# Feed-forward tail: the last two hidden blocks share one PSUM accumulation, with new homes for their activations and second-layer weights, a reordered pool layout and a reworked hand-over to the next norm

A Trainium2 kernel in Tile, reviewed for correctness before it was run.

## The reference

~~~python
import math
import jax, jax.numpy as jnp
from jax import lax
import numpy as np
D_MODEL = 1024
BATCH = 1
SEQ = 1024
DEPTH = 2
CHUNK = 64
N_MIXERS = 2
N_S5 = (DEPTH + 1) // 2
N_GLA = DEPTH // 2
S5_GROUP = 16
S5_GROUPS = D_MODEL // S5_GROUP
S5_STATE = 64
DT_MIN = 1e-3
DT_MAX = 1e-1
GLA_HEADS = 4
GLA_QK = D_MODEL // 2
GLA_DK = GLA_QK // GLA_HEADS
GLA_DV = D_MODEL // GLA_HEADS
GLA_GATE_RANK = 16
GLA_GATE_TAU = 16.0
GLA_IN = 2 * GLA_QK + D_MODEL + GLA_GATE_RANK + D_MODEL
D_FF = 4 * D_MODEL
EPS = 1e-6
kernel_name = "chunk_causal_s5_gla_hybrid"
def rmsnorm(x, g):
    xf = x.astype(jnp.float32)
    y = xf * lax.rsqrt(jnp.mean(xf * xf, axis=-1, keepdims=True) + EPS) * g.astype(jnp.float32)
    return y.astype(x.dtype)
def modulate(h, shift, scale):
    return h * (1.0 + scale[:, None, :]) + shift[:, None, :]
def s5_mixer(u, a_re, a_im, log_dt, b_re, b_im, c_re, c_im, d_skip, w_glu):
    bsz, seq, _ = u.shape
    f32 = jnp.float32
    uf = u.astype(f32).reshape(bsz, seq, S5_GROUPS, S5_GROUP)
    dt = jnp.exp(log_dt.astype(f32))[:, None]
    ar = a_re.astype(f32)
    ai = a_im.astype(f32)
    mag = jnp.exp(ar * dt)
    ph = ai * dt
    lb_re = mag * jnp.cos(ph)
    lb_im = mag * jnp.sin(ph)
    den = ar * ar + ai * ai
    nr = lb_re - 1.0
    ni = lb_im
    f_re = (nr * ar + ni * ai) / den
    f_im = (ni * ar - nr * ai) / den
    br = b_re.astype(f32)
    bi = b_im.astype(f32)
    bb_re = f_re[..., None] * br - f_im[..., None] * bi
    bb_im = f_re[..., None] * bi + f_im[..., None] * br
    bu_re = jnp.einsum('blgh,gph->blgp', uf, bb_re)
    bu_im = jnp.einsum('blgh,gph->blgp', uf, bb_im)
    la_re = jnp.broadcast_to(lb_re, bu_re.shape)
    la_im = jnp.broadcast_to(lb_im, bu_im.shape)
    def combine(left, right):
        a1r, a1i, b1r, b1i = left
        a2r, a2i, b2r, b2i = right
        return (a2r * a1r - a2i * a1i,
                a2r * a1i + a2i * a1r,
                a2r * b1r - a2i * b1i + b2r,
                a2r * b1i + a2i * b1r + b2i)
    _, _, xr, xi = lax.associative_scan(combine, (la_re, la_im, bu_re, bu_im), axis=1)
    y = (jnp.einsum('blgp,ghp->blgh', xr, c_re.astype(f32))
         - jnp.einsum('blgp,ghp->blgh', xi, c_im.astype(f32))
         + d_skip.astype(f32).reshape(S5_GROUPS, S5_GROUP) * uf)
    z = jax.nn.gelu(y.reshape(bsz, seq, D_MODEL)).astype(u.dtype)
    val, gate = jnp.split(z @ w_glu, 2, axis=-1)
    return val * jax.nn.sigmoid(gate)
def gla_mixer(h, w_in, w_gate2, b_gate, g_norm, w_out):
    bsz, seq, _ = h.shape
    n = seq // CHUNK
    f32 = jnp.float32
    proj = h @ w_in
    q, k, v, glr, r = jnp.split(
        proj, [GLA_QK, 2 * GLA_QK, 2 * GLA_QK + D_MODEL, 2 * GLA_QK + D_MODEL + GLA_GATE_RANK], axis=-1)
    log_a = jax.nn.log_sigmoid((glr @ w_gate2 + b_gate).astype(f32)) / GLA_GATE_TAU
    def heads(t, dh):
        return t.reshape(bsz, n, CHUNK, GLA_HEADS, dh).transpose(0, 3, 1, 2, 4).astype(f32)
    q = heads(q, GLA_DK) * (GLA_DK ** -0.5)
    k = heads(k, GLA_DK)
    v = heads(v, GLA_DV)
    gc = jnp.cumsum(heads(log_a, GLA_DK), axis=3)
    g_end = gc[:, :, :, -1:, :]
    k_dec = k * jnp.exp(g_end - gc)
    scores = jnp.einsum('bhncd,bhnsd->bhncs', q, k_dec)
    o_intra = jnp.einsum('bhncs,bhnse->bhnce', scores, v)
    kv = jnp.einsum('bhnsd,bhnse->bhnde', k_dec, v)
    decay = jnp.exp(g_end[:, :, :, 0, :])
    def step(state, inp):
        kv_c, dec_c = inp
        return dec_c[..., None] * state + kv_c, state
    s0 = jnp.zeros((bsz, GLA_HEADS, GLA_DK, GLA_DV), f32)
    _, s_prev = lax.scan(step, s0, (kv.transpose(2, 0, 1, 3, 4), decay.transpose(2, 0, 1, 3)))
    s_prev = s_prev.transpose(1, 2, 0, 3, 4)
    o_inter = jnp.einsum('bhncd,bhnde->bhnce', q * jnp.exp(g_end), s_prev)
    o = o_intra + o_inter
    o = o * lax.rsqrt(jnp.mean(o * o, axis=-1, keepdims=True) + EPS)
    o = o.transpose(0, 2, 3, 1, 4).reshape(bsz, seq, D_MODEL) * g_norm.astype(f32)
    o = o.astype(h.dtype) * jax.nn.silu(r)
    return o @ w_out
def sqrelu_mlp(h, w1, w2):
    a = jax.nn.relu(h @ w1)
    return (a * a) @ w2
def setup_inputs(seed: int = 0) -> dict:
    key = jax.random.key(seed)
    ks = jax.random.split(key, 24)
    f32 = jnp.float32
    nrm = lambda k, shape, s: jax.random.normal(k, shape, f32) * s
    x = jax.random.normal(ks[0], (BATCH, SEQ, D_MODEL), f32)
    c = jax.random.normal(ks[1], (BATCH, D_MODEL), f32)
    w_ada = nrm(ks[2], (DEPTH, D_MODEL, 6 * D_MODEL), 0.5 * D_MODEL ** -0.5)
    b_ada = nrm(ks[3], (DEPTH, 6 * D_MODEL), 0.02)
    norm_mix = 1.0 + nrm(ks[4], (DEPTH, D_MODEL), 0.02)
    norm_mlp = 1.0 + nrm(ks[5], (DEPTH, D_MODEL), 0.02)
    n_idx = jnp.arange(S5_STATE, dtype=f32)
    s5_a_re = -0.5 * jnp.exp(nrm(ks[6], (N_S5, S5_GROUPS, S5_STATE), 0.05))
    s5_a_im = math.pi * n_idx + nrm(ks[7], (N_S5, S5_GROUPS, S5_STATE), 0.05)
    s5_log_dt = jax.random.uniform(ks[8], (N_S5, S5_GROUPS), f32, math.log(DT_MIN), math.log(DT_MAX))
    s5_b_re = nrm(ks[9], (N_S5, S5_GROUPS, S5_STATE, S5_GROUP), (2.0 * S5_GROUP) ** -0.5)
    s5_b_im = nrm(ks[10], (N_S5, S5_GROUPS, S5_STATE, S5_GROUP), (2.0 * S5_GROUP) ** -0.5)
    s5_c_re = nrm(ks[11], (N_S5, S5_GROUPS, S5_GROUP, S5_STATE), S5_STATE ** -0.5)
    s5_c_im = nrm(ks[12], (N_S5, S5_GROUPS, S5_GROUP, S5_STATE), S5_STATE ** -0.5)
    s5_d = nrm(ks[13], (N_S5, D_MODEL), 1.0)
    s5_w_glu = nrm(ks[14], (N_S5, D_MODEL, 2 * D_MODEL), D_MODEL ** -0.5)
    gla_w_in = nrm(ks[15], (N_GLA, D_MODEL, GLA_IN), D_MODEL ** -0.5)
    gla_w_gate2 = nrm(ks[16], (N_GLA, GLA_GATE_RANK, GLA_QK), GLA_GATE_RANK ** -0.5)
    gla_b_gate = nrm(ks[17], (N_GLA, GLA_QK), 0.1)
    gla_g_norm = 1.0 + nrm(ks[18], (N_GLA, D_MODEL), 0.02)
    gla_w_out = nrm(ks[19], (N_GLA, D_MODEL, D_MODEL), D_MODEL ** -0.5)
    w_ff1 = nrm(ks[20], (DEPTH, D_MODEL, D_FF), D_MODEL ** -0.5)
    w_ff2 = nrm(ks[21], (DEPTH, D_FF, D_MODEL), D_FF ** -0.5)
    norm_final = 1.0 + nrm(ks[22], (D_MODEL,), 0.02)
    return {"x": x, "c": c, "w_ada": w_ada, "b_ada": b_ada, "norm_mix": norm_mix, "norm_mlp": norm_mlp,
            "s5_a_re": s5_a_re, "s5_a_im": s5_a_im, "s5_log_dt": s5_log_dt, "s5_b_re": s5_b_re,
            "s5_b_im": s5_b_im, "s5_c_re": s5_c_re, "s5_c_im": s5_c_im, "s5_d": s5_d, "s5_w_glu": s5_w_glu,
            "gla_w_in": gla_w_in, "gla_w_gate2": gla_w_gate2, "gla_b_gate": gla_b_gate,
            "gla_g_norm": gla_g_norm, "gla_w_out": gla_w_out, "w_ff1": w_ff1, "w_ff2": w_ff2,
            "norm_final": norm_final}
def reference(x, c, w_ada, b_ada, norm_mix, norm_mlp, s5_a_re, s5_a_im, s5_log_dt, s5_b_re, s5_b_im,
              s5_c_re, s5_c_im, s5_d, s5_w_glu, gla_w_in, gla_w_gate2, gla_b_gate, gla_g_norm, gla_w_out,
              w_ff1, w_ff2, norm_final):
    cs = jax.nn.silu(c)
    for i in range(DEPTH):
        mod = cs @ w_ada[i] + b_ada[i]
        sh1, sc1, gt1, sh2, sc2, gt2 = jnp.split(mod, 6, axis=-1)
        h = modulate(rmsnorm(x, norm_mix[i]), sh1, sc1)
        j = i // N_MIXERS
        if i % N_MIXERS == 0:
            y = s5_mixer(h, s5_a_re[j], s5_a_im[j], s5_log_dt[j], s5_b_re[j], s5_b_im[j],
                         s5_c_re[j], s5_c_im[j], s5_d[j], s5_w_glu[j])
        else:
            y = gla_mixer(h, gla_w_in[j], gla_w_gate2[j], gla_b_gate[j], gla_g_norm[j], gla_w_out[j])
        x = x + gt1[:, None, :] * y
        h = modulate(rmsnorm(x, norm_mlp[i]), sh2, sc2)
        x = x + gt2[:, None, :] * sqrelu_mlp(h, w_ff1[i], w_ff2[i])
    return rmsnorm(x, norm_final)
_drawn_inputs = setup_inputs
def setup_inputs(seed=0):
    import zlib
    import numpy as np
    out = dict(_drawn_inputs(seed))
    spreads = {}
    factors = {'norm_mix': 7.059,
     'norm_mlp': 4.412,
     's5_a_re': 64.0,
     's5_a_im': 36.528,
     's5_log_dt': 43.376,
     's5_b_re': 47.888,
     's5_b_im': 49.816,
     's5_c_re': 50.512,
     's5_c_im': 51.216,
     'gla_b_gate': 5.653,
     'gla_g_norm': 25.322,
     'norm_final': 7.931}
    for name, (base, spread) in spreads.items():
        noise = np.random.default_rng([zlib.crc32(name.encode()), seed]).standard_normal(out[name].shape)
        drawn = base * np.exp(spread * noise) if base else spread * noise
        out[name] = __import__('jax').numpy.asarray(drawn.astype(out[name].dtype))
    for name, factor in factors.items():
        out[name] = (out[name] * factor).astype(out[name].dtype)
    return out
~~~

## The kernel before

This version passed the check below.

Parts that the change does not touch are left out, as marked.

~~~python
import math
from contextlib import ExitStack, nullcontext
import concourse.bass as bass
import concourse.tile as tile
from concourse import mybir
from concourse.masks import make_identity
from concourse._compat import with_exitstack
F32 = mybir.dt.float32
F32R = mybir.dt.float32r
I32 = mybir.dt.int32
AF = mybir.ActivationFunctionType
ALU = mybir.AluOpType
PSUM = bass.MemoryType.PSUM
DRAM = bass.MemoryType.DRAM
P = 128
L = 1024
D = 1024
KT = D // P
NT = L // P
FF = 4096
TAU = 8
WCOL = 1056
MAGIC = 12582912.0
EPS = 1e-6
PI = math.pi
TWO_PI = 6.283185
# ... lines 27 to 30 left out
INV_A = _split12(INV2PI)
INV_B = _split12(INV2PI - INV_A)
INV_C = INV2PI - INV_A - INV_B
@with_exitstack
def trunk_kernel(ctx, tc, x, c, w_ada, b_ada, norm_mix, norm_mlp, s5_a_re, s5_a_im, s5_log_dt, s5_b_re, s5_b_im,
                 s5_c_re, s5_c_im, s5_d, s5_w_glu, gla_w_in, gla_w_gate2, gla_b_gate, gla_g_norm, gla_w_out,
                 w_ff1, w_ff2, norm_final, out):
    nc = tc.nc
    V, S, G, T = nc.vector, nc.scalar, nc.gpsimd, nc.tensor
    cp = ctx.enter_context(tc.tile_pool(name="cp", bufs=1))
    dp = ctx.enter_context(tc.tile_pool(name="dp", bufs=1, space=DRAM))
    ps = ctx.enter_context(tc.tile_pool(name="ps", bufs=1, space=PSUM))
    wp = ctx.enter_context(tc.tile_pool(name="wp", bufs=1))
    def tt(out, a, b, op, e=None):
        (e or V).tensor_tensor(out=out, in0=a, in1=b, op=op)
    def stt(out, a, s, b, op0, op1):
        V.scalar_tensor_tensor(out=out, in0=a, scalar=s, in1=b, op0=op0, op1=op1)
    def ts(out, a, s1, op0, s2=None, op1=None, e=None):
        kw = {} if op1 is None else {"op1": op1}
        (e or V).tensor_scalar(out=out, in0=a, scalar1=s1, scalar2=s2, op0=op0, **kw)
    def act(out, a, f, **kw):
        S.activation(out=out, in_=a, func=f, **kw)
    def f32(ap):
        return ap.bitcast(F32)
    def bank(tag="mm"):
        return ps.tile([P, 512], F32, tag=tag, name=tag, bufs={"mm": 6, "tp": 2}[tag])
    def stg():
        return pools["st"].tile([P, WCOL], F32, tag="stg", name="stg", bufs=3)
    def stage(src, view=None):
        t = stg()[:, :1024]
        nc.sync.dma_start(out=t if view is None else view(t), in_=src)
        return t
    WSEQ = (["wa"] * 4 + ["mp"] * 5 + ["wa"] * 7 + ["wa"] * 3 + ["wr"] * 3 + ["wa"] * 5 + ["wb"] + ["wa"] * 4 +
            ["wb"] + ["wa"] * 7 + ["wo"] * 2 + ["wa"] * 6)
    def wpair():
        pool = WSEQ.pop(0)
        nb = {"wa": 4, "mp": 5, "wb": 1, "wr": 3, "wo": 2}[pool]
        return [pools[pool].tile([P, WCOL], F32R, tag=t, name=t, bufs=nb) for t in ("wh", "wl")]
    def wsplit(src, view=None, n=1024):
        if src is None:
            s = stg()
            for v, p in view:
                nc.sync.dma_start(out=v(s[:, :n]), in_=p)
            view = None
        else:
            s = stage(src, view)
        h, l = wpair()
        split(h[:, :n], l[:, :n], s[:, :n])
        return (h, l) if view is None else (view(h[:, :n]), view(l[:, :n]))
    def split(h, l, s, e=None):
        act(h, s, AF.Copy)
        tt(l, s, f32(h), ALU.subtract, e)
    def wk():
        return wp.tile([P, 1024], F32, tag="wk", name="wk", bufs=3)
    def row(src, tag="row", bufs=3, pool="ww"):
        t = pools[pool].tile([P, 1024], F32, tag=tag, name="row", bufs=bufs)
        nc.sync.dma_start(out=t, in_=src.to_broadcast([P, 1024]))
        return t
    pools = {}
    def openp(name, side):
        pools[name] = tc.alloc_tile_pool(name=name, bufs=1, side=side, reuse_waits="tile")
        return pools[name]
    def close(*names):
        for n in names:
            pools[n].release()
    zp = openp("zp", "right")
    spb = openp("spb", "right")
    openp("st", "left")
    sp = openp("sp", "left")
    ident = cp.tile([P, P], F32, name="ident")
    make_identity(nc, ident)
    def const(v, name):
        t = cp.tile([P, 1], F32, name=name)
        G.memset(t, v)
        return t
    k_half = cp.tile([P, 8], F32, name="k_half")
    G.memset(k_half, -0.5)
    k_pi2 = const(PI / 2, "k_pi2")
    def rstd_of(ss, n, r=None):
        r = r if r is not None else wp.tile(list(ss.shape), F32, tag="rs", name="rs", bufs=4)
# ... lines 111 to 113 left out
    def rms(xt, junk):
        ss = wp.tile([P, 1], F32, tag="ss", name="ss", bufs=4)
        act(junk, xt, AF.Square, accum_out=ss)
        return rstd_of(ss, D)
    scales = {(1, 1): norm_mix[1:2, :], (0, 4): norm_mlp[0:1, :], (1, 4): norm_mlp[1:2, :]}
    modr = [[dp.tile([1, D], F32, name=f"mod{i}_{j}") for j in range(6)] for i in range(2)]
    crow = sp.tile([KT, P], F32, name="crow")
    nc.sync.dma_start(out=crow, in_=c.rearrange("o (k p) -> (o k) p", p=P))
    ct_ps = bank("tp")
    T.transpose(ct_ps[:, :KT], crow, ident[:KT, :KT])
    csil = cp.tile([P, KT], F32, name="csil")
    act(csil, ct_ps[:, :KT], AF.Silu)
    csb = sp.tile([P, KT, 32], F32, name="csb")
    V.tensor_copy(out=csb, in_=csil.unsqueeze(2).to_broadcast([P, KT, 32]))
    ones = cp.tile([P, 32], F32, name="ones")
    G.memset(ones, 1.0)
    def ada_sum(l, j):
        acc = pools["ww"].tile([P, 1024], F32, tag="nrow", name="adacc", bufs=1)
# ... lines 132 to 138 left out
    def ada_row(l, j, acc):
        bt = wk()[:64, :512]
        for q in range(2):
            nc.sync.dma_start(out=bt[32 * q:32 * q + 32, :],
                              in_=b_ada[l:l + 1, 1024 * j + 512 * q:1024 * j + 512 * q + 512].to_broadcast([32, 512]))
        pst = bank()
        for q in range(2):
            T.matmul(pst[32 * q:32 * q + 32, :], ones, acc[:, 512 * q:512 * (q + 1)], start=True, stop=True)
        tt(bt, pst[:64, :], bt, ALU.add)
        if (l, j) in scales:
            n = pools["ww"].tile([P, 1024], F32, tag="nrow", name="nrow", bufs=1)[:64, :512]
            for q in range(2):
                nc.sync.dma_start(out=n[32 * q:32 * q + 32, :],
                                  in_=scales[l, j][:, 512 * q:512 * q + 512].to_broadcast([32, 512]))
            stt(bt, bt, 1.0, n, ALU.add, ALU.mult)
        for q in range(2):
            nc.sync.dma_start(out=modr[l][j][:, 512 * q:512 * q + 512], in_=bt[32 * q:32 * q + 1, :])
    def norm_T(h, xt, g, sh, evac, order=(0, 1), e=G):
        r = rms(xt, h)
        stt(h, xt, r, g, ALU.mult, ALU.mult)
        tt(h, h, sh, ALU.add, e)
        for q in order:
            pt = bank("tp")
            for k in range(4):
                ins = T.transpose(pt[:, P * k:P * k + P], h[:, P * (4 * q + k):P * (4 * q + k + 1)], ident)
            evac(q, pt.rearrange("p (k t) -> p k t", k=4))
        return ins.ins
    def mm3(pst, ah, al, bh, bl, first, last, **kw):
        T.matmul(pst, ah, bh, start=first, stop=False, **kw)
        T.matmul(pst, ah, bl, start=False, stop=False, **kw)
        return T.matmul(pst, al, bh, start=False, stop=last, **kw)
    x0 = x[0].rearrange("(c t) d -> c t d", t=TAU)
    def big():
        return wp.tile([P, NT, D], F32, tag="big", name="big", bufs=1)
    xb = big()
    NG2 = 32
    NB = 3
    NU = 3
    NE = 4
    prow = sp.tile([96, P], F32, name="prow")
    nc.sync.dma_start(out=prow[0:32, :], in_=s5_a_re[0].rearrange("(q r) p -> q (r p)", r=2))
    nc.sync.dma_start(out=prow[32:64, :], in_=s5_a_im[0].rearrange("(q r) p -> q (r p)", r=2))
    ldt = sp.tile([96, 2], F32, name="ldt")
    nc.sync.dma_start(out=ldt[64:96, :], in_=s5_log_dt[0:1, :].rearrange("o (q r) -> (o q) r", r=2))
    V.tensor_copy(out=prow[64:96, :].rearrange("q (r p) -> q r p", r=2),
                  in_=ldt[64:96, :].unsqueeze(2).to_broadcast([32, 2, 64]))
    drow = sp.tile([8, P], F32, name="drow")
    nc.sync.dma_start(out=drow, in_=s5_d[0:1, :].rearrange("o (b d) -> (o b) d", d=P))
    TbR = spb.tile([P, NB, 8, P], F32, name="Tb")
    XR = spb.tile([P, 2, 2, 4, P], F32, name="X")
    bcs = []
    for e, sb, sc in ((XR.rearrange("p a i q k -> p (a i q k)"), s5_b_re, s5_c_re),
                      (TbR[:, 0:2].rearrange("p a g k -> p (a g k)"), s5_b_im, s5_c_im)):
        cv = e[32:64, :].rearrange("q (h r p) -> q h r p", r=2, h=16)
        bcs.append((e[0:32, :].rearrange("q (x h) -> q h x", h=16), cv.rearrange("q h r p -> q h (r p)")))
        nc.sync.dma_start(out=e[0:32, :], in_=sb[0].rearrange("(q r) p h -> q (r p h)", r=2))
        for r in range(2):
            nc.sync.dma_start(out=cv[:, :, r, :], in_=sc[0].rearrange("(q r) h p -> q r h p", r=2)[:, r])
    arow = sp.tile([24, P], F32, name="arow")
    nc.sync.dma_start(out=arow[0:16, :], in_=b_ada[0:1, 0:2048].rearrange("o (b d) -> (o b) d", d=P))
    nc.sync.dma_start(out=arow[16:24, :], in_=norm_mix[0:1, :].rearrange("o (b d) -> (o b) d", d=P))
    for t in range(TAU):
        nc.sync.dma_start(out=xb[:, 7 - t, :], in_=x0[:, t, :])
    ada_w = {}
    n = 0
    for g in range(4):
        for kh in range(2):
            for i in range(2):
                if n < 3:
                    w = spb.tile([P, 8, P], F32, tag="U", name="U", bufs=NU).rearrange("p g k -> p (g k)")
                elif n < 10:
                    tg, nb = ("LBT", NB) if n < 6 else ("E", NE)
                    w = spb.tile([P, 2, 4, P], F32, tag=tg, name=tg, bufs=nb).rearrange("p i q k -> p (i q k)")
                else:
                    w = zp.tile([P, 1024], F32, tag="pz", name="wada", bufs=9)
# ... lines 214 to 220 left out
    par = sp.tile([P, 3, NG2], F32, name="par")
    act(par, pt[:, :96].rearrange("p (a q) -> p a q", a=3), AF.Copy)
    ar, ai, ld = par[:, 0, :], par[:, 1, :], par[:, 2, :]
    BT = sp.tile([P, NG2, 2, 16], F32, name="BT")
    CT = sp.tile([P, NG2, 2, 16], F32, name="CT")
# ... lines 226 to 233 left out
    R8 = spb.tile([P, 2, 4, P], F32, name="R8")
    G.memset(R8[:, :, :, 0:1], 0.0)
    KsR = sp.tile([P, 2, 2, 240], F32, name="Ks")
    G.memset(KsR[:, :, :, 0:112], 0.0)
    dexp = sp.tile([8, 2, 4, 32], F32, name="dexp")
    G.memset(dexp, 0.0)
    dcol = sp.tile([P, 2, 8], F32, name="dcol")
# ... lines 241 to 245 left out
    mask = sp.tile([P, 16], F32, name="mask")
    V.tensor_reduce(out=mask, in_=ident.rearrange("k (q x) -> k x q", q=4)[:, 0:16, :], op=ALU.add,
                    axis=mybir.AxisListType.X)
    skip = sp.tile([P, 2, 8, 16], F32, name="skip")
    tt(skip, dcol.unsqueeze(3).to_broadcast([P, 2, 8, 16]), mask.unsqueeze(1).unsqueeze(2).to_broadcast([P, 2, 8, 16]),
       ALU.mult, G)
    kd = dp.tile([8, 32, 8, 240], F32, name="kd")
    n_s = [0]
    def small(shape, dt=F32):
        n_s[0] += 1
        return sp.tile(shape, dt, name=f"s{n_s[0]}")
# ... lines 257 to 292 left out
    m8 = spb.tile(sh1, F32, name="m8")
# ... lines 294 to 354 left out
    def tmp(tag="tmp"):
        return (spb if tag == "tmp" else sp).tile([P, 512], F32, tag=tag, name=tag, bufs=6 if tag == "tmp" else 3)
    def cmul(orr, oi, a_r, a_i, b_r, b_i, view, e=None, tag="tmp"):
        for o, p, q, op, eng in ((orr, b_r, b_i, ALU.subtract, (e or (V, V))[0]), (oi, b_i, b_r, ALU.add, (e or (V, V))[1])):
            t0, t1 = view(tmp(tag)), view(tmp(tag))
# ... lines 360 to 370 left out
    BB = sp.tile([P, NG2, 3, 16], F32, name="BB")
# ... lines 372 to 410 left out
    def rotation(b, how):
        sh = [P, 4, 8, 16]
        rt = zp.tile([P, 2, 512], F32, tag="pz", name="rot", bufs=9)
# ... lines 414 to 429 left out
    ENG = {"g": G, "v": V}
# ... lines 431 to 463 left out
    def feed(b, how):
# ... lines 465 to 479 left out
        U = spb.tile([P, 8, P], F32, tag="U", name="U", bufs=NU)
# ... lines 481 to 488 left out
    def tab_e(b, how):
        qs = slice(4 * b, 4 * b + 4)
        sh = [P, 4, 8, 16]
        E = spb.tile([P, 2, 4, P], F32, tag="E", name="E", bufs=NE)
# ... lines 493 to 508 left out
    def tab_lb(b, how):
# ... lines 510 to 513 left out
        LB = stg()[:, :1024].rearrange("p (i q k) -> p i q k", i=2, q=4)
# ... lines 515 to 528 left out
        LBT = spb.tile([P, 2, 4, P], F32, tag="LBT", name="LBT", bufs=NB)
# ... lines 530 to 555 left out
    def states(b, how):
        qs = slice(4 * b, 4 * b + 4)
        R = R8[:, b % 2]
        act(R[:, :, 1:], m8[:, qs].unsqueeze(2).to_broadcast([P, 4, 127]), AF.Copy)
        yield
        U, LBT = UU[b], LT[b]
# ... lines 562 to 571 left out
        W = spb.tile([P, 2, 512], F32, tag="W", name="W", bufs=1)
# ... lines 573 to 585 left out
        X = XR[:, b % 2]
# ... lines 587 to 598 left out
    def output(b, how):
# ... lines 600 to 606 left out
        X, E = XX[b], EE[b]
# ... lines 608 to 615 left out
        z = zp.tile([P, 8, P], F32, tag="pz", name="z", bufs=9)
# ... lines 617 to 625 left out
    def rstd_steps():
        ts(rs, ss, 1.0 / D, ALU.mult, EPS, ALU.add)
        yield
        tt(rs, rs, k_half, ALU.pow, G)
    def square(t):
        act(wk(), xb[:, t, :], AF.Square, accum_out=ss[:, t:t + 1])
    def glu_weights(j, k2s=range(4)):
# ... lines 633 to 676 left out
    def hT():
        return [pools["hp"].tile([P, NT, KT, P], F32R, tag="hT", name="hT", bufs=2) for _ in range(2)]
# ... lines 679 to 685 left out
    def wset(src):
# ... lines 687 to 690 left out
        return [(w[kt // 2][0][:, kt % 2, :], w[kt // 2][1][:, kt % 2, :]) for kt in range(KT)]
    def tok_mm(pst, hT_, t, w, cs=slice(None)):
        hh, hl = (hT_[i][:, t] for i in range(2))
        for kt in range(KT):
            mm3(pst, hh[:, kt, :], hl[:, kt, :], w[kt][0][:, cs], w[kt][1][:, cs], kt == 0, kt == KT - 1)
    def winograd(nk, slot, sink, after=None):
        U = [bank() for _ in range(4)]
        V = []
        for i, (chain, start, th, dh, first) in enumerate((
# ... lines 700 to 709 left out
            for t in range(4):
                sink(4 * th + t, dh, chain[t], first)
    def quadrants(A, W, e, tiles):
        A11, A12, A21, A22 = A
        W11, W12, W21, W22 = W
# ... lines 715 to 737 left out
    xs1 = dp.tile([L, D], F32, name="xs1")
    def put(hT_, t):
        def evac(q, src):
            ks = slice(4 * q, 4 * q + 4)
            split(hT_[0][:, t, ks, :], hT_[1][:, t, ks, :], src)
        return evac
    def first_half(side):
        br = openp("br", side)
        return [[br.tile([P, 4, 512], F32R, name=f"{n}{q + 1}1") for n in "hl"] for q in range(2)]
    def second_half(side):
        return openp("rw", side).tile([P, 2, 4, 512], F32, name="raw")
    def put_block(R, t, xv, g, sh, e=V):
        tk = slice(P * (t % 4), P * (t % 4) + P)
        def evac(q, src):
            if t < 4:
                split(R[q][0][:, :, tk], R[q][1][:, :, tk], src)
            elif q:
                act(R[2][:, 1, :, tk], src, AF.Copy)
            else:
                tt(R[2][:, 0, :, tk], src, R[2][:, 1, :, tk], ALU.subtract)
        return norm_T(stg()[:, :1024], xv, g, sh, evac, (0, 1) if t < 4 else (1, 0), e)
    def put_natural(hT_, t):
        def evac(q, src):
            ks = slice(4 * q, 4 * q + 4)
            v = [hT_[i].rearrange("p T k (c t) -> p t k T c", t=TAU)[:, t, ks] for i in range(2)]
            split(v[0], v[1], src.rearrange("p k (T c) -> p k T c", c=16))
        return evac
    ztrans(0)
    ztrans(1)
    held = [pools["ww"].tile([P, 1024], F32, tag="row", name="held", bufs=3) for _ in range(2)]
    def gated(t, js, u):
        tt(u, u, gt1[:, js], ALU.mult)
        xv = xb[:, 7 - t, js]
        tt(xv, xv, u, ALU.add)
    ADA = [(0, 2), (1, 0), (0, 3), (0, 4), (0, 5), (1, 1), (1, 2), (1, 3), (1, 4), (1, 5)]
    for j in range(4):
        if j > 0:
            wg = glu_weights(j)
        js = slice(256 * j, 256 * j + 256)
        for t in range(NT):
            pst = bank()
            tok_mm(pst, zT, t, wg)
            if j == 0:
                if t + 2 < NT:
                    ztrans(t + 2)
                sg = held[t // 4][:, 256 * (t % 4):256 * (t % 4) + 256]
            else:
                sg = pools["ww"].tile([P, 256], F32, tag="sg", name="sg", bufs=3)
# ... lines 786 to 793 left out
            if j == 3:
                xv = xb[:, 7 - t, :]
                put_block(R, t, xv, g2, sh2)
        if j == 0:
            zp.release()
            openp("mp", "right")
            gt1 = row(modr[0][2])
            for t in range(NT):
                gated(t, js, held[t // 4][:, 256 * (t % 4):256 * (t % 4) + 256])
        if j == 2:
            g2 = row(modr[0][4])
            sh2 = row(modr[0][3])
            pools["mp"].release()
            R = first_half("right") + [second_half("right")]
    close("hp", "ww", "wa", "st")
    NFB = FF // (2 * P)
    def mlp(i, R, xt, lay, keep, turn, finish):
        op = {}
        for n, side, tags in lay:
            openp(n, side)
            for tg in tags:
                op[tg] = pools[n].tile([P, 4, 512], F32R, name=tg) if tg != "gt2" else row(modr[i][5], "gt2", 1, n)
        gt2 = op["gt2"]
        B11, B21, r12, r22 = R[0], R[1], R[2][:, 0], R[2][:, 1]
        B22, T1, T2, T3 = ((op["h" + k], op["l" + k]) for k in ("22", "1", "2", "3"))
        def rot(tag, shape, n, dt=F32R):
            return pools[tag].tile(shape, dt, tag=tag, name=tag, bufs=n)
        def load_a(b):
            R01 = []
            for k in range(2):
                r = wk().rearrange("p (k i f) -> p k i f", k=4, i=2)
                nc.sync.dma_start(out=r.rearrange("p k i f -> p k (i f)"),
                                  in_=w_ff1[i].rearrange("(k p) f -> p k f", p=P)[:, 4 * k:4 * k + 4,
                                                                                 256 * b:256 * b + 256])
                R01.append(r)
            r0, r1 = R01
            s = wk().rearrange("p (k i f) -> p k i f", k=4, i=2)
# ... lines 831 to 837 left out
            for r in (r0, r1, s):
                h, l = (rot("rg", [P, 4, 2, P], 7) for _ in range(2))
                split(h, l, r)
                parts += [(h[:, :, k], l[:, :, k]) for k in range(2)]
            if b > 0:
                tt(r1[:, :, 0], r1[:, :, 0], s[:, :, 1], ALU.subtract, G)
                d = rot("rg", [P, 2, 4, P], 7)
                split(d[:, 0], d[:, 1], r1[:, :, 0])
                parts.append((d[:, 0], d[:, 1]))
            return parts
        def load_w2(f):
            r = wk()
            nc.sync.dma_start(out=r, in_=w_ff2[i, P * f:P * f + P, :])
            tt(r, r, gt2, ALU.mult, G)
            h, l = (rot("w2", [P, 1024], 4) for _ in range(2))
            split(h, l, r)
            return h, l
        def prod(pst, a, b, first, last):
            for k in range(4):
                mm3(pst, a[0][:, k], a[1][:, k], b[0][:, k, :], b[1][:, k, :], first and k == 0, last and k == 3,
                    skip_group_check=True)
        def activate(a2, c, sq, e=V):
            if c is sq:
                stt(sq, c, 0.0, c, ALU.max, ALU.mult)
            else:
                act(sq, c, AF.Relu)
                stt(sq, c, 0.0, sq, ALU.max, ALU.mult)
            split(a2[:, :512], a2[:, 512:], sq, e)
        A = load_a(0)
        for t in range(4):
            tk = slice(P * t, P * t + P)
            for (h, l), r in ((B22, r22), (T3, r12)):
                split(h[:, :, tk], l[:, :, tk], r[:, :, tk])
        def sums():
            halves = [(slice(None), slice(2 * k, 2 * k + 2)) for k in range(2)]
            for s in halves:
                tt(r12[s], f32(B11[0])[s], r12[s], ALU.subtract)
                tt(r12[s], r12[s], f32(B11[1])[s], ALU.add)
                split(T2[0][s], T2[1][s], r12[s])
            for s in halves:
                tt(r22[s], r22[s], r12[s], ALU.subtract)
                split(T1[0][s], T1[1][s], r22[s])
            r4 = [wk().rearrange("p (k t) -> p k t", k=2) for _ in halves]
            for s, r in zip(halves, r4):
                tt(r, f32(B21[0])[s], r12[s], ALU.subtract)
                tt(r, r, f32(B21[1])[s], ALU.add)
            close("rw")
            pt = openp("pt", lay[0][1] == "left" and "right" or "left")
            T4 = [pt.tile([P, 4, 512], F32R, name=n) for n in ("h4", "l4")]
            for s, r in zip(halves, r4):
                split(T4[0][s], T4[1][s], r)
            return T4
        def squares(A, X, w_hook=None):
            A11, S3, A12, A22, S1, S2, S4 = A
            U, G7, H2 = bank(), bank(), bank()
            (s1, s6), (q, s7) = X[0][0], X[1][0]
            done = X[0][1], X[1][1]
            hook = w_hook or (lambda k: None)
            prod(U, A11, B11, True, True)
            act(s1, U, AF.Copy)
            prod(G7, S3, T3, True, True)
            act(s7, G7, AF.Copy)
            hook(0)
            prod(U, S2, T2, False, True)
            act(s6, U, AF.Copy)
            prod(H2, A12, B21, True, True)
# ... lines 904 to 911 left out
            done[1](1, s7, s7)
            prod(U, S4, B22, False, True)
            done[1](0, U, q)
        def square(c, sq):
            if c is sq:
                stt(sq, c, 0.0, c, ALU.max, ALU.mult)
            else:
                act(sq, c, AF.Relu)
                stt(sq, c, 0.0, sq, ALU.max, ALU.mult)
        def plain(b, A):
            last = b == NFB - 1
            a2 = [[rot("a2", [P, 1024], 4) for hf in range(2)] for f in range(2)]
            w2 = []
            if b == 0:
                A11, A21, A12, A22, S5, S1 = A
                tmp = {0: rot("rg", [P, 1024], 7, F32)}
                for f, hf, p0, p1 in ((0, 0, (A11, B11), (A12, B21)), (1, 0, (A21, B11), (A22, B21)),
                                      (0, 1, (S5, B22), (A11, T3)), (1, 1, (S1, B22), (A21, T3))):
                    if not hf:
                        w2.append(load_w2(f))
                    elif not f:
                        tmp[1] = wk()
                    pst = bank()
                    prod(pst, *p0, True, False)
                    prod(pst, *p1, False, True)
                    activate(a2[f][hf], pst, tmp[hf][:, 512 * f:512 * f + 512])
            else:
                X = []
                for hf in range(2):
                    w_ = wk()
                    X.append(((w_[:, :512], w_[:, 512:]), lambda f, c, sq, hf=hf: activate(a2[f][hf], c, sq)))
                squares(A, X, lambda k: w2.append(load_w2(2 * b + k)))
            if last:
                for n, *_ in lay[:keep - 1:-1]:
                    pools[n].release()
                turn()
            else:
                A = load_a(b + 1)
            def ff2(t):
                tk = slice(P * (t % 4), P * (t % 4) + P)
                tl = slice(512 + P * (t % 4), 512 + P * (t % 4) + P)
                pst = [bank(), bank()]
                for f in range(2):
                    a = a2[f][t // 4]
                    for dh in range(2):
                        ds_ = slice(512 * dh, 512 * dh + 512)
                        mm3(pst[dh], a[:, tk], a[:, tl], w2[f][0][:, ds_], w2[f][1][:, ds_], f == 0, f == 1)
                for dh in range(2):
                    ds_ = slice(512 * dh, 512 * dh + 512)
                    tt(xt(t)[:, ds_], pst[dh], xt(t)[:, ds_], ALU.add)
                if last:
                    finish(t, xt(t))
            for t in range(NT):
                ff2(t)
            return A
        def pair(b, A):
            W = []
            for k in range(2):
                for dh in range(2):
                    r = rot("w2", [P, 2, 512], 4, F32)
                    ds_ = slice(512 * dh, 512 * dh + 512)
                    nc.sync.dma_start(out=r, in_=w_ff2[i, 256 * (b + k):256 * (b + k) + 256, ds_].rearrange(
                        "(k p) d -> p k d", p=P))
                    tt(r, r, gt2[:, ds_].unsqueeze(1).to_broadcast([P, 2, 512]), ALU.mult, G)
                    W.append(r)
            Q = []
            for k in range(2):
                X = [rot("a2", [P, 2, 512], 4, F32) for _ in range(2)]
                squares(A, [((x_[:, 0], x_[:, 1]), lambda f, c, sq: square(c, sq)) for x_ in X])
                Q += X
                if k == 0:
                    A = load_a(b + 1)
            Q[1], Q[2] = Q[2], Q[1]
            def sink(t, dh, pst, first):
                y = xt(t)[:, 512 * dh:512 * dh + 512]
                tt(y, pst, y, ALU.add)
            cut = lambda v: [v[:, k] for k in range(2)]
            winograd(2, quadrants([cut(v) for v in Q], [cut(v) for v in W], G,
                                  lambda: [rot("rg", [P, 1024], 7) for _ in range(2)]), sink)
            return load_a(b + 2)
        A = plain(0, A)
        T4 = sums()
        for b in range(1, NFB - 1):
            A = plain(b, A)
        plain(NFB - 1, A)
    hG = []
    rows1 = {}
    wq = []
    def qweights(f):
        src = gla_w_in[0].rearrange("(k p) f -> p k f", p=P)[:, :, P * f:P * f + P]
        view = lambda a: a.rearrange("p (k f) -> p k f", k=KT)
        if f == 3:
            wq.append(wsplit(src, view))
            return
        h, l = (v[:, :1024] for v in wpair())
        r = wk()
        nc.sync.dma_start(out=view(r), in_=src)
        split(h, l, r, G)
        wq.append((view(h), view(l)))
    def turn0():
        close("pt", "br")
        for n in ("hp", "ww", "wa"):
            openp(n, "right")
        hG.append(hT())
        rows1["g"] = row(modr[1][1])
        rows1["s"] = row(modr[1][0])
        openp("nk", "right")
    def fin0(t, xv):
        nc.sync.dma_start(out=xs1.rearrange("(c t) d -> c t d", t=TAU)[:, t, :], in_=xv)
        norm_T(pools["nk"].tile([P, 1024], F32, tag="nk", name="nk", bufs=4), xv, rows1["g"], rows1["s"], put_natural(hG[0], t))
        if 1 <= t < 4:
            qweights(t - 1)
    lay = (("w2", ()), ("a2", ()), ("py", ("l1", "h1")), ("g", ("gt2",)), ("px", ("h2", "l2")), ("rg", ()),
           ("pl", ("l22", "h22", "h3", "l3")))
    mlp(0, R, lambda t: xb[:, 7 - t, :], [(n, "left", t) for n, t in lay], 2, turn0, fin0)
    close("a2", "w2")
    hG = hG[0]
    close("nk")
    openp("st", "right")
    mq = openp("mq", "left")
    NH = 4
    qT = mq.tile([P, NH, L], F32, name="qT")
    w_in = gla_w_in[0]
    def queries(f, hf=None, ph=None):
        w = wq[f]
        n = 512 if ph is None else 256
        pst = bank()
        for kt in range(KT):
            hv = [hG[i][:, :, kt, :] for i in range(2)]
            qo = qT[:, f, :]
            if ph is None:
                hv = [v[:, 4 * hf:4 * hf + 4] for v in hv]
                qo = qo[:, 512 * hf:512 * hf + 512]
            else:
                hv = [v.rearrange("p T (c t) -> p T c t", t=TAU)[:, :, :, ph:ph + 2] for v in hv]
                qo = qo.rearrange("p (c t) -> p c t", t=TAU)[:, :, ph:ph + 2]
            mm3(pst[:, :n], w[0][:, kt, :], w[1][:, kt, :], hv[0], hv[1], kt == 0, kt == KT - 1)
        act(qo, pst[:, :n] if ph is None else pst[:, :n].rearrange("p (c t) -> p c t", t=2), AF.Copy,
            scale=float(P) ** -0.5)
    for ph in range(0, TAU, 2):
        queries(0, ph=ph)
    for hf in range(2):
        for f in (1, 2):
            queries(f, hf)
    vo = big()
    openp("wr", "left")
    vacc = []
    for j in range(2):
        wv = wset(w_in[:, 1024 + 512 * j:1536 + 512 * j])
        for t in range(NT):
            if t == 0:
                vacc.append(ada_sum(*ADA[0]))
            pst = bank()
            tok_mm(pst, hG, t, wv)
            act(vo[:, t, 512 * j:512 * j + 512], pst, AF.Copy)
            if t == 6:
                ada_row(*ADA.pop(0), vacc.pop())
    close("wr")
    openp("wb", "right")
    mp = openp("mp", "left")
    wkk = []
    for k2 in range(4):
        parts = []
        for j in range(2):
            for o, n, c0 in ((0, 256, 512 + 256 * j), (256, 8, 2048 + 8 * j)):
                parts.append((lambda a, o=o, n=n, j=j: a.rearrange("p (k m) -> p k m", k=2)[:, :, 264 * j + o:264 * j + o + n],
                              w_in[2 * k2 * P:2 * k2 * P + 2 * P, c0:c0 + n].rearrange("(k p) n -> p k n", p=P)))
        h, l = wsplit(None, parts, 1056)
        wkk += [(h[:, 528 * k:528 * k + 528], l[:, 528 * k:528 * k + 528]) for k in range(2)]
    qweights(3)
# ... lines 1082 to 1086 left out
    m1 = mp.tile([P, P], F32R, name="m1")
    act(m1, mi[:, :P], AF.Copy)
    ind = mp.tile([P, 32], F32, name="ind")
# ... lines 1090 to 1098 left out
    w2a = mp.tile([96, 512], F32R, name="w2a")
# ... lines 1100 to 1104 left out
    kz = [mp.tile([P, 512], F32, name=f"kz{i}") for i in range(2)]
    kcs = pools["ww"].tile([P, 1024], F32, tag="nrow", name="kcs", bufs=1)
    kcs = [kcs[:, :512], kcs[:, 512:], mp.tile([P, 512], F32, name="kcs2")]
    gls = [mp.tile([P, 3, 32], F32, name=f"gl{i}") for i in range(2)]
# ... lines 1109 to 1117 left out
    def ranks(t):
        pt = bank("tp")
        T.transpose(pt[:96, :P], gls[t % 2].rearrange("p a x -> p (a x)"), ident)
        gT = gTs[t] = mp.tile([96, P], F32R, tag="gT", name="gT", bufs=2)
        act(gT, pt[:96, :P], AF.Copy)
        tt(gT[64:96, :], pt[64:96, :P], f32(gT[64:96, :]), ALU.subtract)
    def gate(t):
# ... lines 1125 to 1131 left out
        er = e1s[t] = pools["ww"].tile([P, 2, 512], F32R, tag="row", name="er", bufs=3)
# ... lines 1133 to 1136 left out
        ge = ges[t] = mp.tile([P, P], F32, tag="ge", name="ge", bufs=2)
        V.tensor_copy(out=ge, in_=gp[:, :P])
    def decay(t):
# ... lines 1140 to 1147 left out
        dec = decs[t] = mp.tile([P, NH, 2], F32, tag="dec", name="dec", bufs=3)
# ... lines 1149 to 1151 left out
    def states(t):
# ... lines 1153 to 1163 left out
        for c2 in range(2):
            S_new = mp.tile([P, NH, 256], F32, tag="S", name="S", bufs=2)
# ... lines 1166 to 1174 left out
    def attend(t, Sc):
# ... lines 1176 to 1181 left out
        ssq = wp.tile([P, NH], F32, tag="ss4", name="ss4", bufs=2)
        for h in range(NH):
            o_h = op[h // 2][:, 256 * (h % 2):256 * (h % 2) + 256]
            act(pools["ww"].tile([P, 256], F32, tag="sg", name="sg", bufs=3), o_h, AF.Square, accum_out=ssq[:, h:h + 1])
# ... lines 1186 to 1200 left out
    ORD = "k00 k01 r0 k11 k10 g0 r1 k20 d0 q0 k21 r2 g1 q1 s0 g2 d1 k30 k31 a0 k40 r3 d2 s1 g3 k41 k50 a1 r4 s2 d3 k51 g4 a2 r5 s3 d4 g5 k60 k61 a3 r6 s4 d5 g6 k70 k71 a4 s5 r7 d6 g7 d7 o00 a5 o01 s6 o02 o03 a6 o04 o06 s7 o05 a7 x0 y0 o07"
# ... lines 1202 to 1227 left out
    R = first_half("left")
# ... lines 1229 to 1248 left out
    KS, KR = 0, 4
# ... lines 1250 to 1257 left out
    wo = wout(0)
    otrans(NT - 1)
    g2 = row(modr[1][4])
    sh2 = row(modr[1][3])
    xa = big()
    for t in range(NT):
        nc.sync.dma_start(out=xa[:, t, :], in_=xs1[P * t:P * t + P, :])
    for j in range(2):
        if j:
            wo = wout(1)
            close("wo")
            R.append(second_half("left"))
        for t in range(NT):
            pst = bank()
            tok_mm(pst, hG, t, wo)
            y = xa[:, t, 512 * j:512 * j + 512]
            tt(y, pst, y, ALU.add)
            if j:
                put_block(R, t, xa[:, t, :], g2, sh2)
    close("st", "wa", "ww", "hp")
    rowf = {}
    def turn1():
        rowf["n"] = row(norm_final.unsqueeze(0), "gt2", 1, "g")
    def fin1(t, xv):
        o = pools["rg"].tile([P, 1024], F32, tag="rg", name="o", bufs=7)
        if t < 6:
            r = rms(xv, o)
            if t % 2 == 0:
                act(o, xv, AF.Copy, scale=r)
                tt(o, o, rowf["n"], ALU.mult, G)
            else:
                stt(o, xv, r, rowf["n"], ALU.mult, ALU.mult)
            nc.sync.dma_start(out=out[0, P * t:P * t + P, :], in_=o)
            return
        hv = [slice(512 * k, 512 * k + 512) for k in range(2)]
        ss = wp.tile([P, 2], F32, tag="ss2", name="ss2", bufs=2)
        for k, s in enumerate(hv):
            act(o[:, s], xv[:, s], AF.Square, accum_out=ss[:, k:k + 1])
        r = wp.tile([P, 1], F32, tag="rs", name="rs", bufs=4)
        tt(r, ss[:, 0:1], ss[:, 1:2], ALU.add)
        rstd_of(r, D, r)
        for k, s in enumerate(hv):
            if k:
                act(o[:, s], xv[:, s], AF.Copy, scale=r)
                tt(o[:, s], o[:, s], rowf["n"][:, s], ALU.mult)
            else:
                stt(o[:, s], xv[:, s], r, rowf["n"][:, s], ALU.mult, ALU.mult)
            nc.sync.dma_start(out=out[0, P * t:P * t + P, s], in_=o[:, s])
    lay = [(n, "right", t) for n, t in lay[::-1]]
    mlp(1, R, lambda t: xa[:, t, :], lay, len(lay), turn1, fin1)
    close(*(n for n, *_ in lay[::-1]), "pt", "br")
_INS = ['x', 'c', 'w_ada', 'b_ada', 'norm_mix', 'norm_mlp', 's5_a_re', 's5_a_im', 's5_log_dt', 's5_b_re', 's5_b_im',
        's5_c_re', 's5_c_im', 's5_d', 's5_w_glu', 'gla_w_in', 'gla_w_gate2', 'gla_b_gate', 'gla_g_norm', 'gla_w_out',
        'w_ff1', 'w_ff2', 'norm_final']
_OUTS = [((1, 1024, 1024), 'float32')]
def kernel(**inputs):
    import numpy as _np
    import concourse.bacc as _bacc
    import concourse.tile as _tile
# ... lines 1317 to 1320 left out
    for name in _INS:
# ... lines 1322 to 1325 left out
        args.append(nc.dram_tensor(f"in_{name}_dram", a.shape, _mybir.dt.from_np(a.dtype), kind="ExternalInput").ap())
    for i, (shape, dtype) in enumerate(_OUTS):
        dt = _mybir.dt.from_np(_np.dtype(dtype))
        args.append(nc.dram_tensor(f"out_{i}_dram", shape, dt, kind="ExternalOutput").ap())
    with _tile.TileContext(nc, schedule_with_timeline_sim=True) as tc:
        trunk_kernel(tc, *args)
    r = _run(nc, [arrays], core_ids=[0])
    got = tuple(r.results[0][f"out_{i}_dram"] for i in range(len(_OUTS)))
    return got[0]
~~~

## The change

The last two hidden blocks of each MLP now run their second matmul as one accumulation over four 128-row slices, so the residual is read and added once instead of twice. The final block's squared activations go into the space of `T2`, which is dead by then. Its raw second-layer weights wait in work tiles until `home()` gives them split buffers, from `wa` in layer 0 and from `rg` in layer 1. To pay for the space, the layer-0 finish normalises seven of the eight residual tiles in place after saving them to `xs1`, so `nk` shrinks to one tile; some multiplies and adds move from GpSimd to VectorE, and the unused `pair` path goes away.

~~~diff
--- before.py
+++ after.py
@@ -59,9 +59,9 @@
     def stage(src, view=None):
         t = stg()[:, :1024]
         nc.sync.dma_start(out=t if view is None else view(t), in_=src)
         return t
-    WSEQ = (["wa"] * 4 + ["mp"] * 5 + ["wa"] * 7 + ["wa"] * 3 + ["wr"] * 3 + ["wa"] * 5 + ["wb"] + ["wa"] * 4 +
+    WSEQ = (["wa"] * 4 + ["mp"] * 5 + ["wa"] * 7 + ["wa"] * 5 + ["wr"] * 3 + ["wa"] * 5 + ["wb"] + ["wa"] * 4 +
             ["wb"] + ["wa"] * 7 + ["wo"] * 2 + ["wa"] * 6)
     def wpair():
         pool = WSEQ.pop(0)
         nb = {"wa": 4, "mp": 5, "wb": 1, "wr": 3, "wo": 2}[pool]
@@ -152,9 +152,9 @@
                                   in_=scales[l, j][:, 512 * q:512 * q + 512].to_broadcast([32, 512]))
             stt(bt, bt, 1.0, n, ALU.add, ALU.mult)
         for q in range(2):
             nc.sync.dma_start(out=modr[l][j][:, 512 * q:512 * q + 512], in_=bt[32 * q:32 * q + 1, :])
-    def norm_T(h, xt, g, sh, evac, order=(0, 1), e=G):
+    def norm_T(h, xt, g, sh, evac, order=(0, 1), e=V):
         r = rms(xt, h)
         stt(h, xt, r, g, ALU.mult, ALU.mult)
         tt(h, h, sh, ALU.add, e)
         for q in order:
@@ -806,9 +806,9 @@
             pools["mp"].release()
             R = first_half("right") + [second_half("right")]
     close("hp", "ww", "wa", "st")
     NFB = FF // (2 * P)
-    def mlp(i, R, xt, lay, keep, turn, finish):
+    def mlp(i, R, xt, lay, keep, home, turn, finish):
         op = {}
         for n, side, tags in lay:
             openp(n, side)
             for tg in tags:
@@ -844,12 +844,15 @@
                 d = rot("rg", [P, 2, 4, P], 7)
                 split(d[:, 0], d[:, 1], r1[:, :, 0])
                 parts.append((d[:, 0], d[:, 1]))
             return parts
-        def load_w2(f):
+        def raw_w2(f):
             r = wk()
             nc.sync.dma_start(out=r, in_=w_ff2[i, P * f:P * f + P, :])
-            tt(r, r, gt2, ALU.mult, G)
+            tt(r, r, gt2, ALU.mult, V if f >= FF // P - 2 else G)
+            return r
+        def load_w2(f):
+            r = raw_w2(f)
             h, l = (rot("w2", [P, 1024], 4) for _ in range(2))
             split(h, l, r)
             return h, l
         def prod(pst, a, b, first, last):
@@ -917,11 +920,14 @@
                 stt(sq, c, 0.0, c, ALU.max, ALU.mult)
             else:
                 act(sq, c, AF.Relu)
                 stt(sq, c, 0.0, sq, ALU.max, ALU.mult)
-        def plain(b, A):
+        def plain(b, A, held=None):
             last = b == NFB - 1
-            a2 = [[rot("a2", [P, 1024], 4) for hf in range(2)] for f in range(2)]
+            if last:
+                a2 = [[v.rearrange("p (x k) t -> p x (k t)", x=2)[:, hf] for hf in range(2)] for v in T2]
+            else:
+                a2 = [[rot("a2", [P, 1024], 4) for hf in range(2)] for f in range(2)]
             w2 = []
             if b == 0:
                 A11, A21, A12, A22, S5, S1 = A
                 tmp = {0: rot("rg", [P, 1024], 7, F32)}
@@ -939,62 +945,55 @@
                 X = []
                 for hf in range(2):
                     w_ = wk()
                     X.append(((w_[:, :512], w_[:, 512:]), lambda f, c, sq, hf=hf: activate(a2[f][hf], c, sq)))
-                squares(A, X, lambda k: w2.append(load_w2(2 * b + k)))
+                squares(A, X, lambda k: w2.append((raw_w2 if last else load_w2)(2 * b + k)))
+            if b == NFB - 2:
+                return load_a(b + 1), a2, w2
             if last:
+                a2 = held[0] + a2
                 for n, *_ in lay[:keep - 1:-1]:
                     pools[n].release()
                 turn()
+                raw, w2 = w2, held[1]
+                for r in raw:
+                    h, l = (v[:, :1024] for v in home())
+                    split(h, l, r)
+                    w2.append((h, l))
             else:
                 A = load_a(b + 1)
-            def ff2(t):
+            nf = len(w2)
+            def ff2(t, pst, fs):
                 tk = slice(P * (t % 4), P * (t % 4) + P)
                 tl = slice(512 + P * (t % 4), 512 + P * (t % 4) + P)
-                pst = [bank(), bank()]
-                for f in range(2):
+                for f in fs:
                     a = a2[f][t // 4]
                     for dh in range(2):
                         ds_ = slice(512 * dh, 512 * dh + 512)
-                        mm3(pst[dh], a[:, tk], a[:, tl], w2[f][0][:, ds_], w2[f][1][:, ds_], f == 0, f == 1)
+                        mm3(pst[dh], a[:, tk], a[:, tl], w2[f][0][:, ds_], w2[f][1][:, ds_], f == 0, f == nf - 1)
+                if f < nf - 1:
+                    return
                 for dh in range(2):
                     ds_ = slice(512 * dh, 512 * dh + 512)
                     tt(xt(t)[:, ds_], pst[dh], xt(t)[:, ds_], ALU.add)
                 if last:
                     finish(t, xt(t))
-            for t in range(NT):
-                ff2(t)
+            t0 = 0
+            if last:
+                early = [[bank(), bank()] for _ in range(2)]
+                for fs in (range(2), range(2, 4)):
+                    for t in range(2):
+                        ff2(t, early[t], fs)
+                t0 = 2
+            for t in range(t0, NT):
+                ff2(t, [bank(), bank()], range(nf))
             return A
-        def pair(b, A):
-            W = []
-            for k in range(2):
-                for dh in range(2):
-                    r = rot("w2", [P, 2, 512], 4, F32)
-                    ds_ = slice(512 * dh, 512 * dh + 512)
-                    nc.sync.dma_start(out=r, in_=w_ff2[i, 256 * (b + k):256 * (b + k) + 256, ds_].rearrange(
-                        "(k p) d -> p k d", p=P))
-                    tt(r, r, gt2[:, ds_].unsqueeze(1).to_broadcast([P, 2, 512]), ALU.mult, G)
-                    W.append(r)
-            Q = []
-            for k in range(2):
-                X = [rot("a2", [P, 2, 512], 4, F32) for _ in range(2)]
-                squares(A, [((x_[:, 0], x_[:, 1]), lambda f, c, sq: square(c, sq)) for x_ in X])
-                Q += X
-                if k == 0:
-                    A = load_a(b + 1)
-            Q[1], Q[2] = Q[2], Q[1]
-            def sink(t, dh, pst, first):
-                y = xt(t)[:, 512 * dh:512 * dh + 512]
-                tt(y, pst, y, ALU.add)
-            cut = lambda v: [v[:, k] for k in range(2)]
-            winograd(2, quadrants([cut(v) for v in Q], [cut(v) for v in W], G,
-                                  lambda: [rot("rg", [P, 1024], 7) for _ in range(2)]), sink)
-            return load_a(b + 2)
         A = plain(0, A)
         T4 = sums()
-        for b in range(1, NFB - 1):
+        for b in range(1, NFB - 2):
             A = plain(b, A)
-        plain(NFB - 1, A)
+        A, *held = plain(NFB - 2, A)
+        plain(NFB - 1, A, held)
     hG = []
     rows1 = {}
     wq = []
     def qweights(f):
@@ -1017,15 +1016,15 @@
         rows1["s"] = row(modr[1][0])
         openp("nk", "right")
     def fin0(t, xv):
         nc.sync.dma_start(out=xs1.rearrange("(c t) d -> c t d", t=TAU)[:, t, :], in_=xv)
-        norm_T(pools["nk"].tile([P, 1024], F32, tag="nk", name="nk", bufs=4), xv, rows1["g"], rows1["s"], put_natural(hG[0], t))
+        norm_T(xv if t < NT - 1 else pools["nk"].tile([P, 1024], F32, name="nk"), xv, rows1["g"], rows1["s"], put_natural(hG[0], t))
         if 1 <= t < 4:
             qweights(t - 1)
-    lay = (("w2", ()), ("a2", ()), ("py", ("l1", "h1")), ("g", ("gt2",)), ("px", ("h2", "l2")), ("rg", ()),
+    lay = (("w2", ()), ("a2", ()), ("px", ("h2", "l2")), ("g", ("gt2",)), ("py", ("l1", "h1")), ("rg", ()),
            ("pl", ("l22", "h22", "h3", "l3")))
-    mlp(0, R, lambda t: xb[:, 7 - t, :], [(n, "left", t) for n, t in lay], 2, turn0, fin0)
-    close("a2", "w2")
+    mlp(0, R, lambda t: xb[:, 7 - t, :], [(n, "left", t) for n, t in lay], 3, wpair, turn0, fin0)
+    close("px", "a2", "w2")
     hG = hG[0]
     close("nk")
     openp("st", "right")
     mq = openp("mq", "left")
@@ -1303,9 +1302,10 @@
             else:
                 stt(o[:, s], xv[:, s], r, rowf["n"][:, s], ALU.mult, ALU.mult)
             nc.sync.dma_start(out=out[0, P * t:P * t + P, s], in_=o[:, s])
     lay = [(n, "right", t) for n, t in lay[::-1]]
-    mlp(1, R, lambda t: xa[:, t, :], lay, len(lay), turn1, fin1)
+    mlp(1, R, lambda t: xa[:, t, :], lay, len(lay),
+        lambda: [pools["rg"].tile([P, 1024], F32R, tag="rg", name="rg", bufs=7) for _ in range(2)], turn1, fin1)
     close(*(n for n, *_ in lay[::-1]), "pt", "br")
 _INS = ['x', 'c', 'w_ada', 'b_ada', 'norm_mix', 'norm_mlp', 's5_a_re', 's5_a_im', 's5_log_dt', 's5_b_re', 's5_b_im',
         's5_c_re', 's5_c_im', 's5_d', 's5_w_glu', 'gla_w_in', 'gla_w_gate2', 'gla_b_gate', 'gla_g_norm', 'gla_w_out',
         'w_ff1', 'w_ff2', 'norm_final']
~~~

## The check

The check is the build for the chip, then a run in the instruction-level simulator with its race detector on. The run must end, and the outputs must be finite and agree with the reference within bounds. The ways it can end:

A. it passes
B. a data race: two accesses to the same memory (SBUF, PSUM or DRAM) that nothing orders, a PSUM bank conflict among them
C. a semaphore race: a wait that different increments can meet, or an increment or clear that is not ordered with a wait and can change what the wait sees
D. deadlock or hang: instructions wait on each other for ever, whether the build finds the cycle, the simulator stops, or the run times out
E. NaN or inf turns up in an output or on the way
F. wrong values: finite, but they differ from the reference by more than the check allows
G. a read of memory that was never written or still holds another tile's data, or an access out of bounds
H. the build refuses the kernel: no space, an operand or instruction that the hardware rules do not allow, or a check of the builder such as low-precision accumulation
I. the chip stops the program with an error

## The review, before the run

**In-place norm in `fin0` (least trust).** The new call is `norm_T(xv if t < NT - 1 else pools["nk"].tile(...), xv, ...)`, so for t = 0..6 both `h` and `xt` are the same slice of `xb`.
- `norm_T` starts with `r = rms(xt, h)`. `rms` runs `act(junk, xt, AF.Square, accum_out=ss)` with `junk = h`.
- That output was harmless scratch while `h` was an `nk` tile. Now it replaces x by x² in `xv`.
- `ss` and `r` are still right, but `stt(h, xt, r, g, ALU.mult, ALU.mult)` then reads x², giving x²·r·g + shift instead of x·r·g + shift.
- Tile orders ACT before VectorE faithfully, so this is no race. No line restores x.
- Only t = 7 keeps a separate `h`. Seven eighths of the tokens enter q, k, v, the gate and r of the GLA layer wrong.
- The residual in `xs1` is safe: its DMA is issued before the square, and the write-after-read is tracked.

**Size of the error.** After the layer-0 MLP the residual has rms near 8 (hidden squares near 26, gate near 0.3). Its channels are heavy-tailed, so x²·r has rms near 3·8. With `norm_mix` near 7, h is about 170 instead of 7. Sign information is lost too. The GLA branch is added to the residual, so no tolerance hides this.

**Finite or not.** Gate logits would have a spread near 170. The body of `gate` is not shown. A bare exp(-z) followed by Ln would overflow past 88, and the hi/lo split would give inf - inf. A form using |z| stays finite. The correct kernel reaches only about 50, so either form would have passed before. This is the real doubt between E and F.

**`T2` as activation storage.** The only visible reader is `prod(U, S2, T2, False, True)`, before the visible `done` calls. Winograd needs T2 in one product only. The view `"p (x k) t -> p x (k t)"` gives four contiguous [P, 1024] float32r slices. The lambda reads `a2` before `a2 = held[0] + a2` rebinds it. Safe.

**Work tiles.** The last block needs two for `X` and two raw weights, with three slots. The fourth waits for an `X` tile, whose release depends only on `squares` and `activate`. No cycle.

**`wa` slots.** There are two `home` pairs and three `qweights` pairs against four slots. The fifth waits for the last `ff2` matmuls, which need nothing from it. `WSEQ` grows from 3 to 5 entries, matching 2 + 3.

**`rg` in layer 1.** `load_a` fills seven. After `squares` they are free; `home` takes four and three remain for `o`. Safe.

**`w2` and `a2`.** Block 14 holds all four of each, and block 15 takes none. Safe.

**PSUM.** `early` holds four of six `mm` banks, one group per bank. `start` is at f = 0 and `stop` at f = `nf - 1` = 3. The first pass returns at f = 1 and the second completes the sum. Safe.

**Pools.** `lay[:keep - 1:-1]` with `keep` = 3 releases pl, rg, py, g and keeps px, a2, w2. `close("px", "a2", "w2")` matches the stack order. In layer 1 the slice is empty. `gt2` is read by `raw_w2` before its release or replacement.

**Space.** The hand-over needs about 213 KiB by count: 16 KiB more for px, 12 less for `nk`. The MLP phase already uses about 221, so it fits.

**Engine moves.** The `V` defaults resolve to VectorE; the list named `V` is local to `winograd`.

Chances: A 2%, B 2%, C 1%, D 4%, E 34%, F 52%, G 2%, H 3%, I 0%.

Forecast: F.

## The result

The version gave wrong values.

~~~text
output 0 (1, 1024, 1024): relative error 1.408e+00 (under 2e-2 is asked for); farthest at (0, 824, 350): -57.044891357421875 for 56.76299285888672
~~~

## The repair

A later version passed the same check. Against the failing version:

~~~diff
--- before.py
+++ after.py
@@ -147,20 +147,20 @@
         tt(bt, pst[:64, :], bt, ALU.add)
         if (l, j) in scales:
             n = pools["ww"].tile([P, 1024], F32, tag="nrow", name="nrow", bufs=1)[:64, :512]
             for q in range(2):
                 nc.sync.dma_start(out=n[32 * q:32 * q + 32, :],
                                   in_=scales[l, j][:, 512 * q:512 * q + 512].to_broadcast([32, 512]))
             stt(bt, bt, 1.0, n, ALU.add, ALU.mult)
         for q in range(2):
             nc.sync.dma_start(out=modr[l][j][:, 512 * q:512 * q + 512], in_=bt[32 * q:32 * q + 1, :])
-    def norm_T(h, xt, g, sh, evac, order=(0, 1), e=V):
-        r = rms(xt, h)
+    def norm_T(h, xt, g, sh, evac, order=(0, 1), e=V, junk=None):
+        r = rms(xt, h if junk is None else junk)
         stt(h, xt, r, g, ALU.mult, ALU.mult)
         tt(h, h, sh, ALU.add, e)
         for q in order:
             pt = bank("tp")
             for k in range(4):
                 ins = T.transpose(pt[:, P * k:P * k + P], h[:, P * (4 * q + k):P * (4 * q + k + 1)], ident)
             evac(q, pt.rearrange("p (k t) -> p k t", k=4))
         return ins.ins
     def mm3(pst, ah, al, bh, bl, first, last, **kw):
@@ -1011,19 +1011,20 @@
         close("pt", "br")
         for n in ("hp", "ww", "wa"):
             openp(n, "right")
         hG.append(hT())
         rows1["g"] = row(modr[1][1])
         rows1["s"] = row(modr[1][0])
         openp("nk", "right")
     def fin0(t, xv):
         nc.sync.dma_start(out=xs1.rearrange("(c t) d -> c t d", t=TAU)[:, t, :], in_=xv)
-        norm_T(xv if t < NT - 1 else pools["nk"].tile([P, 1024], F32, name="nk"), xv, rows1["g"], rows1["s"], put_natural(hG[0], t))
+        nk = pools["nk"].tile([P, 1024], F32, tag="nk", name="nk", bufs=1)
+        norm_T(xv if t < NT - 1 else nk, xv, rows1["g"], rows1["s"], put_natural(hG[0], t), junk=nk)
         if 1 <= t < 4:
             qweights(t - 1)
     lay = (("w2", ()), ("a2", ()), ("px", ("h2", "l2")), ("g", ("gt2",)), ("py", ("l1", "h1")), ("rg", ()),
            ("pl", ("l22", "h22", "h3", "l3")))
     mlp(0, R, lambda t: xb[:, 7 - t, :], [(n, "left", t) for n, t in lay], 3, wpair, turn0, fin0)
     close("px", "a2", "w2")
     hG = hG[0]
     close("nk")
     openp("st", "right")
~~~

## Which parts matter

Each of these was run through the same check:

- only the part of the repair at lines 156 to 157 (from `def norm_T(h, xt, g, sh, evac, order=(0, 1), e=V):`) of the failing version: gave wrong values, as before

## Why

The fault lies in how `fin0` calls `norm_T`. The changed call is `norm_T(xv if t < NT - 1 else pools["nk"].tile([P, 1024], F32, name="nk"), xv, ...)`. For t = 0 to 6, the parameters `h` and `xt` are therefore one slice of `xb`.

`norm_T` opens with `r = rms(xt, h)`, and `rms` runs `act(junk, xt, AF.Square, accum_out=ss)` with `junk = h`. Its wanted result is the sum in `ss`. The elementwise squares have to be written somewhere, and here they go over x itself. The order for one such t is:

1. The DMA to `xs1` reads the residual x from `xv`.
2. The Square activation reads x, sums x² into `ss`, and writes x² into `xv`.
3. `rstd_of` forms r from `ss`, which is still correct.
4. `stt(h, xt, r, g, ALU.mult, ALU.mult)` reads x² and writes x²·r·g.
5. `tt(h, h, sh, ALU.add, e)` adds the shift. The transposes then carry the result into `hG`.

Nothing is unordered here. The square's write waits for the DMA's read, and each later instruction waits for the earlier ones whose results it reads, so the race detector has nothing to report.

`hG` feeds the GLA projections shown in `queries` and in the `vo` loop. Seven of every eight tokens enter them wrong, with the sign of each channel gone. Tokens with t = 7 keep a correct `h`, but they share 64-token chunks with wrong keys and values.

The residual in `xs1` is right and is reloaded into `xa`. The GLA branch added to it is wrong, and everything downstream inherits that.

The reported place fits. Row 824 is 8·103 + 0, so t = 0, one of the squared tokens. The final rmsnorm gives all rows a similar size, wrong ones included. If the relative error is a ratio of norms, 1.408 is close to √2. That is the value for an output of the right size with almost no correlation to the reference. The opposite signs, -57.04 for 56.76, agree with this. The tool text does not define the measure.

The repair has two parts. `norm_T` gains `junk=None` and calls `rms(xt, h if junk is None else junk)`. `fin0` allocates an `nk` tile on every trip and passes `junk=nk`. The squares now land in `nk`, so x survives until `stt`, which may write over it in place because each output element takes x from its own place alone, together with r and g. For t = 7, `h` and `junk` are both `nk` while x stays in `xv`, which is the old pattern.

This cures the arithmetic and does not merely quiet the check. The `norm_T` part alone still gave wrong values, as it must: with `junk` left at `None` the scratch is `h` again. The `fin0` part alone was not run. As written it would pass a keyword that the failing `norm_T` does not accept, so the two parts belong together.

`tag="nk"` and `bufs=1` only state that all trips share one slot. The repair leaves untouched `T2` as activation storage, the four-slice accumulation, the `WSEQ` entries, `home`, the pool order and the move to VectorE. All of these stand in the version that passed.

No run shows the intermediate values of `h`. The output was finite, but the body of `gate` is left out, so the text does not show why nothing overflowed.

## On a chip

Yes: the instructions themselves overwrite x with x² and then normalise the squares, so a chip that executed them faithfully would also produce wrong numbers, with no error raised. This rests on the code; no chip run is shown.

## The review in hindsight

The review was right in both cause and letter. The deciding step was following one buffer through two parameter names: "for t = 0..6 both `h` and `xt` are the same slice of `xb`", then opening `rms` and finding that `junk = h` is written in full before `stt` reads `xt`.

It also separated what survived (`ss`, `r`, the copy in `xs1`) from what did not. That explains why the fault reaches the output only through the GLA branch.

Its sizes, such as h near 170 and gate logits reaching about 50 in the correct kernel, are hand estimates that no run confirms. The 34% for NaN rested on the form of `gate`, whose body is left out, and that was a fair doubt. The places it closed as safe, such as `T2`, the `wa` slots, the `early` banks and the pool order, all stand unchanged in the version that passed.

## What to carry to other kernels

When a change makes a helper work in place, open every function that it passes the output to and list each write before the last read of the input. A scratch output that must be written only to obtain `accum_out` is a real write and replaces the input if the two alias. Correct ordering and a silent race detector say nothing about this, so compare the values. When a repair adds an optional parameter, check that the call that needs it passes it: the parameter alone changed nothing here.
